# Hybrid layer: SSD scan, forgetting attention and gated feed-forward block

A Trainium2 kernel in Tile, and a series of changes to it. Each change is traced through the code, then its result is given.

The kernel computes one layer over 512 tokens of width 1024: a two-group SSD scan, sixteen-head attention with cumulative forget biases, an output projection added into `x2`, and a gated feed-forward block whose down projection is seven block products. Most weights arrive by `nc.sync` in `wraw`; ScalarE copies them into a high part `wh`, VectorE or GpSimd subtracts to form the low part `wl`, and `mm3` adds three TensorE products in a PSUM bank. The eight PSUM banks are divided into three slots in `pg`, four in `pm` and one in `po`, and SBUF pools are closed and others opened between phases. Tile places every semaphore and gives out slots by tag, while `tc.high_priority` lets the scan and the attention run ahead of the projections written around them.

## The inputs

The reference program's inputs, by name, type and shape:

~~~text
x: float32 [1, 512, 1024]
norm_mix_w: float32 [1, 1024]
w_in: float32 [1, 1024, 5664]
ssd_conv_w: float32 [1, 4, 1536]
ssd_conv_b: float32 [1, 1536]
ssd_dt_bias: float32 [1, 16]
ssd_a_log: float32 [1, 16]
ssd_d: float32 [1, 16]
ssd_norm_w: float32 [1, 1024]
fox_f_bias: float32 [1, 16]
fox_q_norm_w: float32 [1, 64]
fox_k_norm_w: float32 [1, 64]
w_out: float32 [1, 2048, 1024]
norm_ffn_w: float32 [1, 1024]
w_up: float32 [1, 1024, 5632]
ffn_conv_w: float32 [1, 3, 5632]
ffn_conv_b: float32 [1, 5632]
w_down: float32 [1, 2816, 1024]
~~~

## The kernel

This version passes the check below.

~~~python
from contextlib import ExitStack
import concourse.bass as bass
import concourse.tile as tile
from concourse import mybir
from concourse._compat import with_exitstack
from concourse.masks import make_identity
F32 = mybir.dt.float32
F32R = mybir.dt.float32r
AF = mybir.ActivationFunctionType
ALU = mybir.AluOpType
AX = mybir.AxisListType
PSUM = bass.MemoryType.PSUM
P = 128
SEQ = 512
D = 1024
NK = D // P
NTB = SEQ // P
EPS = 1e-6
NEG = -1e30
SSD_HEADS = 16
GROUPS = 2
HPG = SSD_HEADS // GROUPS
FOX_GROUPS = 4
FOX_HPG = 4
HD = 64
D_FF = 2816
NFF = D_FF // P
AHEAD = 2000
WARM = 8
ACT_SQ = (1, 3, 5, 7)
LOW_PART = {
    "feat": "pddddddddp",
    "o0": "d",
    "o2": "d",
    "o4": "pd",
    "o5": "pd",
    "o6": "pd",
    "o7": "pd",
    "qk1": "dppd",
    "qk2": "pppd",
    "qk3": "dddd",
    "v0": "dd",
    "v1": "pd",
    "v2": "pd",
    "v3": "dd",
    "z1": "pdpd",
}
C_MIX, C_SCW, C_SCB, C_FCW, C_FCB, C_QW, C_KW, C_END = 0, 8, 56, 68, 200, 244, 245, 246
@with_exitstack
def tile_hybrid_layer(
    ctx: ExitStack,
    tc: tile.TileContext,
    x: bass.AP,
    xT: bass.AP,
    wdtf: bass.AP,
    wz: bass.AP,
    wxbc: bass.AP,
    wqkv: bass.AP,
    wout: bass.AP,
    wup: bass.AP,
    wdown: bass.AP,
    pcol: bass.AP,
    norm_ffn_w: bass.AP,
    pdtf: bass.AP,
    ftri: bass.AP,
    ssd_norm_w: bass.AP,
    ssd_d: bass.AP,
    out: bass.AP,
):
    nc = tc.nc
    act, dve, pool, pe = nc.scalar, nc.vector, nc.gpsimd, nc.tensor
    cp = ctx.enter_context(tc.tile_pool(name="cp", bufs=1))
    wp = ctx.enter_context(tc.tile_pool(name="wp", bufs=2))
    pg = ctx.enter_context(tc.tile_pool(name="pg", bufs=3, space=PSUM))
    pm = ctx.enter_context(tc.tile_pool(name="pm", bufs=4, space=PSUM))
    po = ctx.enter_context(tc.tile_pool(name="po", bufs=1, space=PSUM))
    dp = ctx.enter_context(tc.tile_pool(name="dp", bufs=1, space=bass.MemoryType.DRAM))
    cs_d = dp.tile([P, P], F32, tag="cs_d", name="cs_d")
    cf_d = dp.tile([16, NTB, P], F32, tag="cf_d", name="cf_d")
    def raw(ap):
        return ap.bitcast(F32)
    taken = {}
    def low_part(key):
        order = LOW_PART.get(key, "p")
        n = taken.get(key, 0)
        taken[key] = n + 1
        return dve if order[n % len(order)] == "d" else pool
    def load_split(src, sub=None):
        r = wp.tile([P, 1024], F32, tag="wraw", name="wraw", bufs=5)
        nc.sync.dma_start(r, src)
        h = wp.tile([P, 1024], F32R, tag="wh", name="wh", bufs=3)
        l = wp.tile([P, 1024], F32R, tag="wl", name="wl", bufs=3)
        act.copy(h, r)
        (sub or dve).tensor_tensor(out=l, in0=r, in1=raw(h), op=ALU.subtract)
        return h, l
    def mm3(o, ah, al, bh, bl, start, stop, grouped=True):
        kw = {} if grouped else {"skip_group_check": True}
        pe.matmul(o, ah, bh, start=start, stop=False, **kw)
        pe.matmul(o, ah, bl, start=False, stop=False, **kw)
        pe.matmul(o, al, bh, start=False, stop=stop, **kw)
    def bank(name="g"):
        return pg.tile([P, 512], F32, tag="g", name=name)
    def mbank(name="m"):
        return pm.tile([P, 512], F32, tag="m", name=name)
    def rsqrt(dst, src, scale, shape):
        dve.tensor_scalar(out=dst, in0=src, scalar1=scale, scalar2=EPS, op0=ALU.mult, op1=ALU.add)
        pool.tensor_tensor(out=dst, in0=dst, in1=mhalf[:, 0 : shape], op=ALU.pow)
    pc = cp.tile([P, C_END], F32, tag="pc", name="pc")
    ident = cp.tile([P, P], F32, tag="ident", name="ident")
    make_identity(nc, ident)
    ones = cp.tile([P, P], F32, tag="ones", name="ones")
    dve.memset(ones, 1.0)
    mhalf = cp.tile([P, 16], F32, tag="mhalf", name="mhalf")
    dve.memset(mhalf, -0.5)
    warm = cp.tile([P, 16], F32, tag="warm", name="warm")
    act.copy(warm, mhalf)
    x2 = cp.tile([P, NTB, D], F32, tag="x2", name="x2")
    def token_scale(rr, bc, ss, diag_pool):
        rsqrt(rr, ss, 1.0 / D, NTB)
        dg = diag_pool.tile([P, NTB, P], F32, tag="diag", name="diag", bufs=1)
        dve.tensor_mul(
            dg, ident[:, None, :].broadcast_to([P, NTB, P]), rr[:, :, None].broadcast_to([P, NTB, P])
        )
        ps = mbank("rbc")
        pe.matmul(ps, ones, dg.rearrange("p a b -> p (a b)"), start=True, stop=True)
        act.copy(bc, ps)
    pxt = ctx.enter_context(tc.tile_pool(name="pxt", bufs=1))
    actx = ExitStack()
    pa = actx.enter_context(tc.tile_pool(name="pa", bufs=1))
    xh = pxt.tile([P, NK, SEQ], F32R, tag="xh", name="xh")
    xl = pxt.tile([P, NK, SEQ], F32R, tag="xl", name="xl")
    R = pa.tile([P, SEQ], F32, tag="R", name="R")
    r = cp.tile([P, NTB], F32, tag="r", name="r")
    rhalf = cp.tile([P, NTB], F32, tag="rhalf", name="rhalf")
    dsk = pa.tile([P, SSD_HEADS], F32, tag="dsk", name="dsk")
    tokS = pa.tile([P, 2, NTB, 32], F32, tag="tokS", name="tokS")
    nacs = pa.tile([P, NTB, SSD_HEADS], F32, tag="nacs", name="nacs")
    eacs = pa.tile([P, NTB, SSD_HEADS], F32, tag="eacs", name="eacs")
    px_ctx = ExitStack()
    px = px_ctx.enter_context(tc.tile_pool(name="px", bufs=1))
    first = [wp.tile([P, 1024], F32R, tag=t, name=t, bufs=3) for t in ("wh", "wl")]
    wdt = px.tile([P, NK, 64], F32R, tag="wdt", name="wdt")
    def load_x(k):
        xr = px.tile([P, SEQ], F32, tag="xr", name="xr", bufs=NK)
        nc.sync.dma_start(xr, xT[k])
        return xr
    def load_first(half):
        c = slice(half * 512, (half + 1) * 512)
        w = px.tile([P, 512], F32, tag="wr", name="wr", bufs=2)
        nc.sync.dma_start(w, wxbc[8][:, c])
        return c, w
    def split_first(c, w):
        act.copy(first[0][:, c], w)
        dve.tensor_tensor(out=first[1][:, c], in0=w, in1=raw(first[0][:, c]), op=ALU.subtract)
    def split_x(k, xr):
        w = pc[:, C_MIX + k : C_MIX + k + 1]
        act.activation(xh[:, k, :], xr, AF.Copy, scale=w)
        dve.scalar_tensor_tensor(
            out=xl[:, k, :], in0=xr, scalar=w, in1=raw(xh[:, k, :]), op0=ALU.mult, op1=ALU.subtract
        )
    def load_dt():
        w = px.tile([P, NK, 32], F32, tag="wdr", name="wdr")
        nc.sync.dma_start(w.rearrange("p k m -> p (k m)"), wdtf)
        act.copy(wdt[:, :, 0:32], w)
        pool.tensor_tensor(out=wdt[:, :, 32:64], in0=w, in1=raw(wdt[:, :, 0:32]), op=ALU.subtract)
    pdt, b0, spin = bank(), bank(), bank()
    for _ in range(WARM):
        pe.matmul(spin[:, :P], ones, ones, start=True, stop=True)
    load_dt()
    sqs = []
    for k in range(NK):
        xr = load_x(k)
        if k == 0:
            nc.sync.dma_start(pc[:, 0:NK], pcol[:, 0:NK])
        split_x(k, xr)
        sq = px.tile([P, SEQ], F32, tag="sq", name="sq", bufs=NK)
        if k in ACT_SQ:
            act.activation(sq, xr, AF.Square)
        else:
            pool.tensor_tensor(out=sq, in0=xr, in1=xr, op=ALU.mult)
        sqs.append(sq)
        if k in (1, 3):
            split_first(*load_first(k // 2))
    for k in range(NK):
        pe.matmul(pdt[:64, :], wdt[:, k, :], xh[:, k, :], start=k == 0, stop=False, skip_group_check=True)
        pe.matmul(pdt[:32, :], wdt[:, k, 0:32], xl[:, k, :], start=False, stop=k == NK - 1, skip_group_check=True)
        c = slice(k * P, (k + 1) * P)
        mm3(b0, first[0][:, c], first[1][:, c], xh[:, k, :], xl[:, k, :], k == 0, k == NK - 1)
    nc.sync.dma_start(pc[:, NK:], pcol[:, NK:])
    qw8 = cp.tile([P, 1], F32, tag="qw8", name="qw8")
    dve.tensor_scalar(out=qw8, in0=pc[:, C_QW : C_QW + 1], scalar1=HD**-0.5, scalar2=None, op0=ALU.mult)
    kw = pc[:, C_KW : C_KW + 1]
    half_w = cp.tile([P, C_FCW], F32, tag="half_w", name="half_w")
    dve.tensor_scalar(out=half_w, in0=pc[:, 0:C_FCW], scalar1=0.5, scalar2=None, op0=ALU.mult)
    def feature_tile(src, o=None):
        h, l = src if isinstance(src, tuple) else load_split(src, sub=low_part("feat"))
        o = bank() if o is None else o
        for k in range(NK):
            mm3(
                o, h[:, k * P : (k + 1) * P], l[:, k * P : (k + 1) * P], xh[:, k, :], xl[:, k, :],
                k == 0, k == NK - 1,
            )
        return o
    second = load_split(wxbc[10], sub=low_part("second"))
    for k in range(1, NK):
        dve.tensor_add(sqs[0], sqs[0], sqs[k])
    with tc.high_priority(AHEAD):
        for tb in range(NTB):
            pe.matmul(spin[:, tb : tb + 1], sqs[0][:, tb * P : (tb + 1) * P], ones[:, 0:1], start=True, stop=True)
        token_scale(r, R, spin[:, 0:NTB], px)
    dve.tensor_scalar(out=rhalf, in0=r, scalar1=0.5, scalar2=None, op0=ALU.mult)
    px_ctx.close()
    def out_proj(pairs, m, halves=(0, 1)):
        for half in halves:
            ws = [load_split(wout[pair, half], sub=low_part("o%d" % pairs[0])) for pair in pairs]
            banks = {}
            for t0 in (0, 2):
                for n, (h, l) in enumerate(ws):
                    for tb in (t0, t0 + 1):
                        s = slice(tb * P, (tb + 1) * P)
                        if n == 0:
                            banks[tb] = bank("po")
                        for j in range(2):
                            k = 2 * n + j
                            c = slice(j * 512, (j + 1) * 512)
                            mm3(
                                banks[tb], m[k][0][:, s], m[k][1][:, s], h[:, c], l[:, c],
                                k == 0, k == 2 * len(pairs) - 1,
                            )
                        if n == len(ws) - 1:
                            dst = x2[:, tb, half * 512 : (half + 1) * 512]
                            dve.tensor_add(dst, banks[tb], dst)
    pss_ctx = ExitStack()
    pss = pss_ctx.enter_context(tc.tile_pool(name="pss", bufs=1, reuse_waits="tile"))
    def tmp(tag, name):
        return pss.tile([P, 512], F32, tag=tag, name=name, bufs=4 if tag == "t" else 2)
    def dt_f():
        v = cp.tile([P, 3], F32, tag="v", name="v")
        nc.sync.dma_start(v, pdtf)
        carry = pss.tile([P, P], F32, tag="yt", name="carry", bufs=2)
        nc.sync.dma_start(carry, ftri)
        sgn = v[:, 0:1]
        sb = cp.tile([P, 1], F32, tag="sb", name="sb")
        dve.tensor_mul(sb, sgn, v[:, 1:2])
        mv = cp.tile([P, 1], F32, tag="mv", name="mv")
        act.activation(mv, v[:, 2:3], AF.Exp)
        dve.tensor_scalar(out=mv, in0=mv, scalar1=-1.0, scalar2=None, op0=ALU.mult)
        def pdtile(name):
            tags = {"u": "y", "e": "y", "den": "state", "q": "yt", "ser": "xdt", "ad": "state", "cs": "xdt"}
            return tmp(tags[name], name)[:, :P]
        u = pdtile("u")
        e = pdtile("e")
        for c in range(NTB):
            s, rows = slice(c * P, (c + 1) * P), slice(c * 32, (c + 1) * 32)
            act.copy(u[rows], pdt[32:64, s])
            dve.tensor_add(u[rows], pdt[0:32, s], u[rows])
            dve.tensor_mul(u[rows], u[rows], R[rows, s])
        dve.tensor_scalar(out=u, in0=u, scalar1=sgn, scalar2=sb, op0=ALU.mult, op1=ALU.add)
        dve.scalar_tensor_tensor(out=e, in0=u, scalar=-1.0, in1=u, op0=ALU.mult, op1=ALU.min)
        act.activation(e, e, AF.Exp)
        den = pdtile("den")
        dve.tensor_scalar(out=den, in0=e, scalar1=2.0, scalar2=None, op0=ALU.add)
        dve.reciprocal(den, den)
        dve.tensor_mul(e, e, den)
        q = pdtile("q")
        dve.tensor_mul(q, e, e)
        ser = pdtile("ser")
        dve.tensor_scalar(out=ser, in0=q, scalar1=1.0 / 17, scalar2=None, op0=ALU.mult)
        for n in (15, 13, 11, 9, 7, 5, 3):
            dve.scalar_tensor_tensor(out=ser, in0=ser, scalar=1.0 / n, in1=q, op0=ALU.add, op1=ALU.mult)
        dve.scalar_tensor_tensor(out=ser, in0=ser, scalar=1.0, in1=e, op0=ALU.add, op1=ALU.mult)
        dve.tensor_scalar(out=u, in0=u, scalar1=0.0, scalar2=None, op0=ALU.max)
        dve.scalar_tensor_tensor(out=ser, in0=ser, scalar=2.0, in1=u, op0=ALU.mult, op1=ALU.add)
        ad = pdtile("ad")
        dve.tensor_scalar(out=ad, in0=ser, scalar1=mv, scalar2=None, op0=ALU.mult)
        cs = pdtile("cs")
        dve.tensor_tensor_scan(out=cs, data0=ones, data1=ad, initial=0.0, op0=ALU.mult, op1=ALU.add)
        pt = mbank("pt")
        pe.matmul(pt[:, 256:257], carry, cs[:, P - 1 : P], start=True, stop=True)
        dve.tensor_scalar(out=cs, in0=cs, scalar1=pt[:, 256:257], scalar2=None, op0=ALU.add)
        nc.sync.dma_start(cs_d, cs)
        for c in range(NTB):
            nc.sync.dma_start(cf_d[:, c, :], cs[c * 32 + 16 : (c + 1) * 32, :])
        for j, t in enumerate((ser, cs)):
            pe.transpose(pt[:, j * P : (j + 1) * P], t, ident)
        dve.tensor_copy(tokS.rearrange("p a b c -> p (a b c)"), pt[:, 0:256])
        dve.tensor_scalar(out=nacs, in0=tokS[:, 1, :, 0:16], scalar1=-1.0, scalar2=None, op0=ALU.mult)
        act.activation(eacs, tokS[:, 1, :, 0:16], AF.Exp)
        nc.sync.dma_start(dsk, ssd_d[0:1, :].to_broadcast([P, SSD_HEADS]))
    def token_block(src, key="tb"):
        tiles = [bank("pq") for _ in range(2)]
        for kh in range(2):
            h, l = load_split(src[kh], sub=low_part(key))
            for b in range(2):
                for j in range(4):
                    k = 4 * kh + j
                    for c in range(2):
                        tb = 2 * b + c
                        s = slice(tb * P, (tb + 1) * P)
                        mm3(
                            tiles[b][:, c * 256 : (c + 1) * 256], xh[:, k, s], xl[:, k, s],
                            h[:, j * 256 : (j + 1) * 256], l[:, j * 256 : (j + 1) * 256],
                            k == 0 and c == 0, k == NK - 1, grouped=False,
                        )
        return tiles
    def ssd_proj(g):
        x_tok = [pss.tile([P, 512], F32, tag="x_tok", name="x_tok", bufs=7) for _ in range(NTB)]
        bT = pss.tile([P, SEQ], F32, tag="bT", name="bT", bufs=2)
        cT = pss.tile([P, SEQ], F32, tag="cT", name="cT", bufs=2)
        b_tok = pss.tile([P, NTB, P], F32, tag="b_tok", name="b_tok", bufs=2)
        gz = [pss.tile([P, 512], F32, tag="gz", name="gz", bufs=6) for _ in range(NTB)]
        for j in [8 + g, 10 + g] + list(range(4 * g, 4 * g + 4)):
            o = early.pop(j, None) or feature_tile(wxbc[j])
            xp = tmp("t", "xp")
            dve.tensor_mul(xp, o, R)
            dst = bT if j in (8, 9) else cT if j > 9 else tmp("t", "xs")
            cw = C_SCW + 4 * j
            act.activation(
                dst, xp, AF.Identity, scale=half_w[:, cw + 3 : cw + 4], bias=half_w[:, C_SCB + j : C_SCB + j + 1]
            )
            for s in range(1, 4):
                dve.scalar_tensor_tensor(
                    out=dst[:, s:], in0=xp[:, : SEQ - s], scalar=half_w[:, cw + 3 - s : cw + 4 - s], in1=dst[:, s:],
                    op0=ALU.mult, op1=ALU.add,
                )
            act.activation(xp, dst, AF.Tanh)
            dve.scalar_tensor_tensor(out=dst, in0=xp, scalar=1.0, in1=dst, op0=ALU.add, op1=ALU.mult)
            if j < 10:
                t = po.tile([P, 512], F32, tag="o", name="xT")
                for c in range(NTB):
                    pe.transpose(t[:, c * P : (c + 1) * P], dst[:, c * P : (c + 1) * P], ident)
                tv = t.rearrange("p (c f) -> p c f", c=NTB)
                if j < 8:
                    jj = j - 4 * g
                    for c in range(NTB):
                        act.copy(x_tok[c][:, jj * P : (jj + 1) * P], tv[:, c, :])
                else:
                    act.copy(b_tok, tv)
        for half in range(2):
            tiles = token_block(wz[2 * g + half], "z%d" % g)
            for tb in range(NTB):
                o = tiles[tb // 2][:, (tb % 2) * 256 : (tb % 2 + 1) * 256]
                dst = gz[tb][:, half * 256 : (half + 1) * 256]
                th = pss.tile([P, 256], F32, tag="th", name="th", bufs=2)
                act.activation(dst, o, AF.Copy, scale=rhalf[:, tb : tb + 1])
                act.activation(th, o, AF.Tanh, scale=rhalf[:, tb : tb + 1])
                dve.scalar_tensor_tensor(out=dst, in0=th, scalar=1.0, in1=dst, op0=ALU.add, op1=ALU.mult)
        return x_tok, bT, cT, b_tok, gz
    def heads(ap):
        return ap.rearrange("p (h d) -> p h d", h=HPG)
    def per_head(ap):
        return ap[:, :, None].broadcast_to([P, HPG, HD])
    def ssd_scan(g, x_tok, bT, cT, b_tok, gz):
        mh = pa.tile([P, 4, SEQ], F32R, tag="msh", name="msh")
        ml = pa.tile([P, 4, SEQ], F32R, tag="msl", name="msl")
        hs = slice(g * HPG, (g + 1) * HPG)
        nwb = pss.tile([P, 512], F32, tag="nwb", name="nwb", bufs=1)
        nc.sync.dma_start(nwb, ssd_norm_w[0:1, g * 512 : (g + 1) * 512].to_broadcast([P, 512]))
        state = None
        for c in range(NTB):
            s = slice(c * P, (c + 1) * P)
            sc = pss.tile([P, HPG, P], F32, tag="sc", name="sc", bufs=2)
            nc.sync.dma_start(sc, cs_d[None, c * 32 + g * HPG : c * 32 + (g + 1) * HPG, :].to_broadcast([P, HPG, P]))
            last = sc[:, :, P - 1]
            xdt = pss.tile([P, 512], F32, tag="xdt", name="xdt", bufs=2)
            pool.tensor_tensor(out=heads(xdt), in0=heads(x_tok[c]), in1=per_head(tokS[:, 0, c, hs]), op=ALU.mult)
            if c < NTB - 1:
                dte = pss.tile([P, 2, HPG], F32, tag="dte", name="dte", bufs=2)
                dve.tensor_sub(dte[:, 0, :], last, tokS[:, 1, c, hs])
                dve.tensor_copy(dte[:, 1, :], last)
                act.activation(dte, dte, AF.Exp)
            pool.affine_select(
                out=sc, in_=sc, pattern=[[0, HPG], [1, P]], compare_op=ALU.is_ge, fill=NEG, base=0,
                channel_multiplier=-1,
            )
            for h in range(HPG):
                act.activation(sc[:, h, :], sc[:, h, :], AF.Exp, bias=nacs[:, c, g * HPG + h : g * HPG + h + 1])
            cb = mbank("cb")
            pe.matmul(cb[:, :P], bT[:, s], cT[:, s], start=True, stop=True)
            dve.tensor_mul(sc, sc, cb[:, None, :P].broadcast_to([P, HPG, P]))
            yd = mbank("yd")
            for h in range(HPG):
                pe.matmul(yd[:, h * HD : (h + 1) * HD], sc[:, h, :], xdt[:, h * HD : (h + 1) * HD], start=True, stop=True)
            y = tmp("y", "y")
            pool.tensor_tensor(out=heads(y), in0=heads(x_tok[c]), in1=per_head(dsk[:, hs]), op=ALU.mult)
            dve.tensor_add(y, yd, y)
            if c > 0:
                yo = mbank("yo")
                pe.matmul(yo, cT[:, s], state, start=True, stop=True)
                t = tmp("yt", "yt")
                dve.tensor_mul(heads(t), heads(yo), per_head(eacs[:, c, hs]))
                dve.tensor_add(y, y, t)
            if c < NTB - 1:
                dve.tensor_mul(heads(xdt), heads(xdt), per_head(dte[:, 0, :]))
                st = mbank("st")
                pe.matmul(st, b_tok[:, c, :], xdt, start=True, stop=True)
                new = pss.tile([P, 512], F32, tag="state", name="state", bufs=2)
                if state is None:
                    dve.tensor_copy(new, st)
                else:
                    pool.tensor_tensor(out=heads(new), in0=heads(state), in1=per_head(dte[:, 1, :]), op=ALU.mult)
                    dve.tensor_add(new, st, new)
                state = new
            dve.tensor_mul(y, y, gz[c])
            ss = pss.tile([P, 1], F32, tag="ss", name="ss", bufs=2)
            t = tmp("yt", "yt")
            act.activation(t, y, AF.Square, accum_out=ss)
            rsqrt(ss, ss, 1.0 / 512, 1)
            dve.scalar_tensor_tensor(
                out=y, in0=y, scalar=ss, in1=nwb, op0=ALU.mult, op1=ALU.mult
            )
            tp = mbank("yT")
            for j in range(4):
                pe.transpose(tp[:, j * P : (j + 1) * P], y[:, j * P : (j + 1) * P], ident)
            tv = tp.rearrange("p (j f) -> p j f", j=4)
            act.copy(mh[:, :, s], tv)
            dve.tensor_sub(ml[:, :, s], tv, raw(mh[:, :, s]))
        return [(mh[:, j, :], ml[:, j, :]) for j in range(4)]
    pq_ctx = ExitStack()
    def qk_proj(gi, t):
        tiles = token_block(wqkv[gi, t], "qk%d" % gi)
        tok = pa.tile([P, NTB, 256], F32, tag="tok", name="tok", bufs=4)
        ms = pa.tile([P, 16], F32, tag="ms", name="ms", bufs=2)
        for tb in range(NTB):
            o = tiles[tb // 2][:, (tb % 2) * 256 : (tb % 2 + 1) * 256]
            act.activation(tok[:, tb, :], o, AF.Copy, scale=r[:, tb : tb + 1])
            sq = pa.tile([P, 256], F32, tag="sq", name="sq", bufs=2)
            act.activation(sq, o, AF.Square, scale=r[:, tb : tb + 1])
            dve.tensor_reduce(
                out=ms[:, tb * 4 : tb * 4 + 4], in_=sq.rearrange("p (a b) -> p a b", b=HD), op=ALU.add, axis=AX.X
            )
        rsqrt(ms, ms, 1.0 / HD, 16)
        tv = tok.rearrange("p t (h d) -> p (t h) d", d=HD)
        dve.tensor_mul(tv, tv, ms[:, :, None].broadcast_to([P, 16, HD]))
        return tok
    def v_proj(gi):
        tiles = token_block(wqkv[gi, 2], "v%d" % gi)
        v = pa.tile([P, NTB, 4, 2 * HD], F32R, tag="v", name="v", bufs=2)
        for tb in range(NTB):
            c = (tb % 2) * 256
            o = tiles[tb // 2][:, c : c + 256].rearrange("p (h d) -> p h d", d=HD)
            act.activation(v[:, tb, :, 0:HD], o, AF.Copy, scale=r[:, tb : tb + 1])
            dve.scalar_tensor_tensor(
                out=v[:, tb, :, HD:], in0=o, scalar=r[:, tb : tb + 1], in1=raw(v[:, tb, :, 0:HD]),
                op0=ALU.mult, op1=ALU.subtract,
            )
        return v
    LO, HI = slice(0, HD), slice(HD, P)
    HALVES = ((LO, HI), (HI, LO))
    QOFF = (0, 128, 384, 768)
    def fox_qk(pair, tq, tk):
        qs = [pf.tile([P, SEQ], F32R, tag="qs", name="qs", bufs=4) for _ in range(2)]
        ks = [pf.tile([P, 2, SEQ], F32R, tag="ks", name="ks", bufs=4) for _ in range(2)]
        pr = pair % 2
        for tok, w in ((tk, kw), (tq, qw8)):
            t = mbank("qkT")
            for tb in range(NTB):
                pe.transpose(t[:, tb * P : (tb + 1) * P], tok[:, tb, pr * P : (pr + 1) * P], ident)
            for hd, (own, other) in enumerate(HALVES):
                src, sw = t[own, :], w[own]
                if tok is tq:
                    h, l = qs[hd][own, :], qs[hd][other, :]
                else:
                    h, l = ks[hd][own, 0, :], ks[hd][own, 1, :]
                act.activation(h, src, AF.Copy, scale=sw)
                dve.scalar_tensor_tensor(out=l, in0=src, scalar=sw, in1=raw(h), op0=ALU.mult, op1=ALU.subtract)
                if tok is tk:
                    nc.sync.dma_start(raw(ks[hd][other, :, :]), raw(ks[hd][own, :, :]))
        osum = pf.tile([P, SEQ], F32, tag="osum", name="osum", bufs=2)
        return qs, ks, osum
    def fox_probs(head, qs, ks):
        cum = pf.tile([P, SEQ], F32, tag="cum", name="cum", bufs=2)
        nc.sync.dma_start(
            cum, cf_d.rearrange("h c t -> h (c t)")[head : head + 1, :].to_broadcast([P, SEQ])
        )
        nm = pf.tile([P, NTB], F32, tag="nm", name="nm", bufs=2)
        sm = pf.tile([P, NTB], F32, tag="sm", name="sm", bufs=2)
        bias = pf.tile([P, 1280], F32, tag="bias", name="bias", bufs=2)
        prob = pf.tile([P, 1280], F32, tag="prob", name="prob", bufs=2)
        for qb in range(NTB):
            n = (qb + 1) * P
            b = bias[:, QOFF[qb] : QOFF[qb] + n]
            edge = tokS[:, 1, qb, 16 + head : 17 + head]
            if qb == 0:
                act.activation(b, cum[:, :n], AF.Identity, scale=-1.0, bias=edge)
            else:
                (dve if qb == 2 else pool).tensor_scalar(
                    out=b, in0=cum[:, :n], scalar1=-1.0, scalar2=edge, op0=ALU.mult, op1=ALU.add
                )
            pool.affine_select(
                out=b[:, n - P :], in_=b[:, n - P :], pattern=[[-1, P]], compare_op=ALU.is_ge, fill=NEG, base=0,
                channel_multiplier=1,
            )
        for qb in range(NTB):
            n = (qb + 1) * P
            b = bias[:, QOFF[qb] : QOFF[qb] + n]
            p = prob[:, QOFF[qb] : QOFF[qb] + n]
            sps = mbank("S")
            qst = qs[:, qb * P : (qb + 1) * P]
            pe.matmul(sps[:, :n], qst, ks[:, 0, :n], start=True, stop=False)
            pe.matmul(sps[:, :n], qst, ks[:, 1, :n], start=False, stop=True)
            dve.tensor_tensor_reduce(
                out=p, in0=sps[:, :n], in1=b, scale=-1.0, scalar=-NEG, op0=ALU.add, op1=ALU.min,
                accum_out=nm[:, qb : qb + 1],
            )
            act.activation(p, p, AF.Exp, scale=-1.0, bias=nm[:, qb : qb + 1], accum_out=sm[:, qb : qb + 1])
        dve.reciprocal(sm, sm)
        for qb in range(NTB):
            p = prob[:, QOFF[qb] : QOFF[qb] + (qb + 1) * P]
            dve.tensor_scalar(out=p, in0=p, scalar1=sm[:, qb : qb + 1], scalar2=None, op0=ALU.mult)
        return prob
    def fox_values(head, prob, v, osum):
        lh = head % 4
        own, other = HALVES[head % 2]
        where = {}
        for n, kbs in enumerate(((0,), (1, 3), (2,))):
            w = sum(SEQ - kb * P for kb in kbs)
            t = mbank("pT")
            ph = pf.tile([P, w], F32R, tag="ph%d" % n, name="ph", bufs=2 if n == 0 else 1)
            pl = pf.tile([P, w], F32R, tag="pl%d" % n, name="pl", bufs=2 if n == 0 else 1)
            w = 0
            for kb in kbs:
                where[kb] = (ph, pl, w)
                for qb in range(kb, NTB):
                    o = QOFF[qb] + kb * P
                    pe.transpose(t[:, w : w + P], prob[:, o : o + P], ident)
                    w += P
            act.copy(ph, t[:, :w])
            dve.tensor_sub(pl, t[:, :w], raw(ph))
        o = po.tile([P, 512], F32, tag="o", name="o")
        for kb in range(NTB):
            ph, pl, w = where[kb]
            s = slice(w, w + SEQ - kb * P)
            cols = o[:, kb * P :]
            if kb < NTB - 1:
                passes = ((P, slice(0, P), ph), (HD, slice(0, HD), pl))
            else:
                passes = ((HD, slice(0, HD), ph), (HD, slice(HD, P), ph), (HD, slice(0, HD), pl))
            for n, (m, vc, pt) in enumerate(passes):
                pe.matmul(
                    cols[:m], v[:, kb, lh, vc], pt[:, s], start=kb == 0 and n == 0, stop=kb == NTB - 1,
                    skip_group_check=True,
                )
        act.copy(osum[own, :], o[other, :])
        dve.tensor_add(osum[own, :], o[own, :], osum[own, :])
        if head % 2 == 0:
            return None
        mh = pf.tile([P, SEQ], F32R, tag="mfh", name="mfh", bufs=2)
        ml = pf.tile([P, SEQ], F32R, tag="mfl", name="mfl", bufs=2)
        act.copy(mh, osum)
        dve.tensor_sub(ml, osum, raw(mh))
        return mh, ml
    def urgent():
        return tc.high_priority(AHEAD)
    early = {8: b0, 10: feature_tile(second), 0: feature_tile(wxbc[0], po.tile([P, 512], F32, tag="o", name="j0"))}
    dt_f()
    st0 = ssd_proj(0)
    with urgent():
        m0 = ssd_scan(0, *st0)
    for tb in range(NTB):
        nc.sync.dma_start(x2[:, tb, :], x[tb * P : (tb + 1) * P, :])
    st1 = ssd_proj(1)
    out_proj((0, 1), m0)
    with urgent():
        m1 = ssd_scan(1, *st1)
    qk, vs = {}, {}
    def project(g):
        qk[g] = [qk_proj(g, 0), qk_proj(g, 1)]
    def project_v(g):
        vs[g] = v_proj(g)
    project(0)
    project_v(0)
    pss_ctx.close()
    pf_ctx = ExitStack()
    pf = pf_ctx.enter_context(tc.tile_pool(name="pf", bufs=1, reuse_waits="tile"))
    pairs, probs, mf = {}, {}, []
    def start_pair(p):
        with urgent():
            pairs[p] = fox_qk(p, *qk[p // 2])
    def start_head(n):
        qs, ks, _ = pairs[n // 2]
        with urgent():
            probs[n] = fox_probs(n, qs[n % 2], ks[n % 2])
    def end_head(n):
        with urgent():
            m = fox_values(n, probs.pop(n), vs[n // 4], pairs[n // 2][2])
        if m is not None:
            mf.append(m)
    fillers = {
        0: ["q1"], 3: ["v1"], 4: ["q2", "v2"], 5: ["o0"], 8: ["q3"], 9: ["a0", "o1"], 10: ["v3"], 12: ["o2"],
        15: ["a1"],
    }
    def fill(name):
        if name[0] == "a":
            out_proj((2, 3), m1, halves=(int(name[1:]),))
        elif name[0] == "q":
            project(int(name[1:]))
        elif name[0] == "v":
            project_v(int(name[1:]))
        else:
            g = int(name[1:])
            out_proj((4 + g,), mf[2 * g : 2 * g + 2])
    start_pair(0)
    start_head(0)
    start_head(1)
    for n in range(16):
        for f in fillers.get(n, ()):
            fill(f)
        if n % 2 == 0 and n < 14:
            start_pair(n // 2 + 1)
        end_head(n)
        if n + 2 < 16:
            start_head(n + 2)
    out_proj((7,), mf[6:8])
    hh = pxt.tile([P, NK, SEQ], F32R, tag="xh", name="hh")
    hl = pxt.tile([P, NK, SEQ], F32R, tag="xl", name="hl")
    nw = pa.tile([P, D], F32, tag="tok", name="nw", bufs=4)
    nc.sync.dma_start(nw, norm_ffn_w.to_broadcast([P, D]))
    for half in range(2):
        c = slice(half * 512, (half + 1) * 512)
        ks = slice(half * 4, half * 4 + 4)
        for tb in range(NTB):
            s = slice(tb * P, (tb + 1) * P)
            with urgent():
                xw = pa.tile([P, 512], F32, tag="tok", name="xw", bufs=4)
                (dve if (half, tb) == (1, 3) else pool).tensor_tensor(out=xw, in0=x2[:, tb, c], in1=nw[:, c], op=ALU.mult)
                t = mbank("hT")
                for j in range(4):
                    pe.transpose(t[:, j * P : (j + 1) * P], xw[:, j * P : (j + 1) * P], ident)
                tv = t.rearrange("p (j f) -> p j f", j=4)
                act.copy(hh[:, ks, s], tv)
                dve.tensor_sub(hl[:, ks, s], tv, raw(hh[:, ks, s]))
    pf_ctx.close()
    actx.close()
    pb = ctx.enter_context(tc.tile_pool(name="pb", bufs=1, reuse_waits="tile"))
    NH = NFF // 2
    HT = SEQ // 2
    N1, N2 = slice(0, 512), slice(512, 1024)
    def operand(slot=None):
        if slot is None:
            hl_ = [pb.tile([P, NH, HT], F32R, tag=t, name=t, bufs=2) for t in ("oh", "ol")]
            return hl_[0], hl_[1]
        pair_ = [pxt.tile([P, NK, SEQ], F32R, tag=t, name="o" + t) for t in ("xh", "xl")]
        return tuple(
            t.rearrange("p a b -> p (a b)")[:, 0 : NH * HT].rearrange("p (a b) -> p a b", b=HT) for t in pair_
        )
    a11, a12 = operand(), operand()
    a22 = pb.tile([P, NH, HT], F32, tag="a22", name="a22")
    S1, S2, S3, S4 = [pb.tile([P, NH, HT], F32, tag="S%d" % n, name="sum%d" % n) for n in (1, 2, 3, 4)]
    r2 = pb.tile([P, NTB], F32, tag="r2", name="r2")
    ss = pb.tile([P, NTB], F32, tag="ss", name="ss")
    UNITS = [(k, min(k + 2, NH)) for k in range(0, NH, 2)]
    B11, B12, B21, B22 = 0, 1, 2, 3
    def part(q, u):
        return wdown[q, :, UNITS[u][0] * 512 : UNITS[u][1] * 512]
    def load_unit(q, u):
        rw = wp.tile([P, 1024], F32, tag="wraw", name="wraw", bufs=5)
        nc.sync.dma_start(rw[:, 0 : (UNITS[u][1] - UNITS[u][0]) * 512], part(q, u))
        return rw
    def split_unit(u, src):
        n = (UNITS[u][1] - UNITS[u][0]) * 512
        h = wp.tile([P, 1024], F32R, tag="wh", name="wh", bufs=3)
        l = wp.tile([P, 1024], F32R, tag="wl", name="wl", bufs=3)
        act.copy(h[:, :n], src[:, :n])
        dve.tensor_tensor(out=l[:, :n], in0=src[:, :n], in1=raw(h[:, :n]), op=ALU.subtract)
        return h, l
    pu_ctx = ExitStack()
    pu = pu_ctx.enter_context(tc.tile_pool(name="pu", bufs=1, reuse_waits="tile"))
    R2 = pu.tile([P, SEQ], F32, tag="R2", name="R2")
    def up_proj(fs, cuts):
        ws = [load_split(wup[f]) for f in fs]
        os = [bank("up") for _ in fs]
        w = SEQ // cuts
        for cut in range(cuts):
            s = slice(cut * w, (cut + 1) * w)
            for o, (h, l) in zip(os, ws):
                for k in range(NK):
                    ks = slice(k * P, (k + 1) * P)
                    mm3(
                        o[:, s], h[:, ks], l[:, ks], hh[:, k, s], hl[:, k, s], k == 0 and cut == 0, k == NK - 1,
                        grouped=cuts == 1,
                    )
        return os
    early = up_proj((0, NFF), 2)
    for tb in range(NTB):
        junk = pu.tile([P, D], F32, tag="junk", name="junk", bufs=2)
        act.activation(junk, x2[:, tb, :], AF.Square, accum_out=ss[:, tb : tb + 1])
    token_scale(r2, R2, ss, pu)
    def split_into(o, src, lo, hi):
        act.copy(o[0][:, lo:hi, :], src[:, lo:hi, :])
        dve.tensor_sub(o[1][:, lo:hi, :], src[:, lo:hi, :], raw(o[0][:, lo:hi, :]))
    def gated(j):
        both = []
        for part in range(2):
            f = part * NFF + j
            o = early[part] if j == 0 else up_proj((f,), 1)[0]
            xp = pu.tile([P, SEQ], F32, tag="up", name="up", bufs=3)
            dve.tensor_mul(xp, o, R2)
            a = pu.tile([P, SEQ], F32, tag="ua", name="ua", bufs=5)
            cw = C_FCW + 3 * f
            act.activation(a, xp, AF.Identity, scale=pc[:, cw + 2 : cw + 3], bias=pc[:, C_FCB + f : C_FCB + f + 1])
            for s in range(1, 3):
                dve.scalar_tensor_tensor(
                    out=a[:, s:], in0=xp[:, : SEQ - s], scalar=pc[:, cw + 2 - s : cw + 3 - s], in1=a[:, s:],
                    op0=ALU.mult, op1=ALU.add,
                )
            both.append(a)
        act.activation(both[0], both[0], AF.Silu)
        return both
    def sums(j, g, k, val):
        g1, g2 = g[:, 0:HT], g[:, HT:]
        pool.tensor_tensor(out=k, in0=k, in1=val, op=ALU.mult)
        k1, k2 = k[:, 0:HT], k[:, HT:]
        act.copy(a12[0][:, j, :], k1)
        dve.tensor_sub(a12[1][:, j, :], k1, raw(a12[0][:, j, :]))
        act.copy(a22[:, j, :], k2)
        pool.tensor_tensor(out=S1[:, j, :], in0=g2, in1=k2, op=ALU.subtract)
        pool.tensor_tensor(out=S2[:, j, :], in0=S1[:, j, :], in1=g1, op=ALU.subtract)
        pool.tensor_tensor(out=S4[:, j, :], in0=k1, in1=S2[:, j, :], op=ALU.add)
    for j in range(NH):
        g, val = gated(j)
        pool.tensor_tensor(out=g, in0=g, in1=val, op=ALU.mult)
        act.copy(a11[0][:, j, :], g[:, 0:HT])
        dve.tensor_sub(a11[1][:, j, :], g[:, 0:HT], raw(a11[0][:, j, :]))
        pool.tensor_tensor(out=S3[:, j, :], in0=g[:, 0:HT], in1=g[:, HT:], op=ALU.subtract)
        k, val = gated(j + NH)
        if j < NH - 1:
            sums(j, g, k, val)
    ready = [split_unit(u, load_unit(B11, u)) for u in range(3)]
    sums(NH - 1, g, k, val)
    pu_ctx.close()
    pt_ = ctx.enter_context(tc.tile_pool(name="pt", bufs=1, reuse_waits="tile"))
    T = [pt_.tile([P, 512 * (b - a)], F32, tag="T%d" % a, name="T%d" % a) for a, b in UNITS]
    def fresh(q, u):
        nc.sync.dma_start(T[u], part(q, u))
    def gather(q, u):
        nc.gpsimd.dma_start(T[u], part(q, u), accum_op=ALU.add)
    Y, Z, X1, X2 = (
        [mbank("Y") for _ in range(2)], [mbank("Z") for _ in range(2)], [bank("X") for _ in range(2)], None
    )
    ADD, SUB = ALU.add, ALU.subtract
    PRODUCTS = (
        (B11, None, Y, True, ((0, 0, ADD, False),)),
        (B21, None, X1, True, ((0, 0, ADD, True),)),
        (None, S1, Z, True, ((2, 512, ADD, False),)),
        (None, S2, Y, False, ((0, 512, SUB, False),)),
        (None, a22, X2, True, ((2, 0, ADD, False),)),
        (None, S3, Y, False, ((2, 0, ADD, True), (2, 512, SUB, True))),
        (B22, S4, Z, False, ((0, 512, ADD, True),)),
    )
    def next_sum(n, u):
        if n == 0:
            fresh(B11, u)
            gather(B12, u)
        elif n in (2, 3):
            gather(B22 if n == 2 else B21, u)
        elif n == 4:
            fresh(B22, u)
            gather(B12, u)
    ops = [a11, a12]
    for n, (quarter, _, tiles, start, adds) in enumerate(PRODUCTS):
        nxt = PRODUCTS[n + 1][1] if n + 1 < len(PRODUCTS) else None
        if nxt is not None:
            ops.append(operand(1 if n % 3 == 1 else None))
        tiles = [bank("X") for _ in range(2)] if tiles is None else tiles
        lhs = ops[n]
        final = n == len(PRODUCTS) - 1
        held = []
        for u, (lo, hi) in enumerate(UNITS):
            if n == 0 and u < len(ready):
                h, l = ready[u]
            else:
                h, l = split_unit(u, T[u] if quarter is None else load_unit(quarter, u))
            next_sum(n, u)
            if nxt is not None and u in (1, 2, 3):
                split_into(ops[n + 1], nxt, 4 * (u - 1), min(4 * u, NH))
            held.append((lo, hi, h, l))
            if u == len(UNITS) - 2:
                continue
            todo = [(k, i, b) for b in held for k in range(b[0], b[1]) for i in range(2)]
            held = []
            if u == len(UNITS) - 1:
                todo.sort(key=lambda t: t[1])
            for k, i, (lo_, _, h_, l_) in todo:
                c = slice((k - lo_) * 512, (k - lo_ + 1) * 512)
                s = slice(i * P, (i + 1) * P)
                mm3(
                    tiles[i], lhs[0][:, k, s], lhs[1][:, k, s], h_[:, c], l_[:, c], start and k == 0, k == NH - 1,
                    grouped=False,
                )
                if k == NH - 1:
                    for row, col, op, done in adds:
                        tb = row + i
                        cuts = 2 if final and i == 1 else 1
                        w = 512 // cuts
                        for cut in range(cuts):
                            c = slice(cut * w, (cut + 1) * w)
                            oc = slice(col + cut * w, col + (cut + 1) * w)
                            dve.tensor_tensor(out=x2[:, tb, oc], in0=x2[:, tb, oc], in1=tiles[i][:, c], op=op)
                            if done:
                                nc.sync.dma_start(out[tb * P : (tb + 1) * P, oc], x2[:, tb, oc])
def _feature(w, np):
    k, n = w.shape
    return np.ascontiguousarray(w.reshape(k // 128, 128, n // 128, 128).transpose(2, 1, 0, 3)).reshape(n // 128, 128, k)
def _pairs(w, np):
    k, n = w.shape
    return np.ascontiguousarray(w.reshape(k // 256, 2, 128, n // 512, 512).transpose(0, 3, 2, 1, 4)).reshape(
        k // 256, n // 512, 128, 1024
    )
def _lay_out(i, np):
    w_in = i["w_in"][0]
    x = i["x"][0]
    def cols(v):
        return v.reshape(-1, 128).T
    def taps(v):
        t, n = v.shape
        return v.reshape(t, n // 128, 128).transpose(2, 1, 0).reshape(128, -1)
    dt, f = w_in[:, 2560:2576], w_in[:, 5648:5664]
    dtf = np.concatenate([dt, f], axis=1)
    qw, kw = i["fox_q_norm_w"][0], i["fox_k_norm_w"][0]
    pcol = np.concatenate(
        [
            cols(i["norm_mix_w"][0]), taps(i["ssd_conv_w"][0]), cols(i["ssd_conv_b"][0]),
            taps(i["ffn_conv_w"][0]), cols(i["ffn_conv_b"][0]), np.concatenate([qw, qw])[:, None],
            np.concatenate([kw, kw])[:, None],
        ],
        axis=1,
    )
    db, fb, al = i["ssd_dt_bias"][0], i["fox_f_bias"][0], i["ssd_a_log"][0]
    one = np.ones(16, np.float32)
    rows = [np.concatenate([one, -one]), np.concatenate([db, fb]), np.concatenate([al, np.zeros_like(al)])]
    pdtf = np.tile(np.stack(rows, axis=1), (4, 1))
    ftri = np.kron(np.triu(np.ones((4, 4), np.float32), 1), np.diag(np.repeat(np.float32([0, 1]), 16)))
    return {
        "x": x,
        "xT": x.T.reshape(8, 128, 512),
        "wdtf": dtf.reshape(8, 128, 32).transpose(1, 0, 2).reshape(128, 256),
        "wz": w_in[:, 0:1024].reshape(2, 4, 128, 4, 256).transpose(3, 0, 2, 1, 4).reshape(4, 2, 128, 1024),
        "wxbc": _feature(w_in[:, 1024:2560], np),
        "wqkv": w_in[:, 2576:5648].reshape(2, 4, 128, 3, 4, 256).transpose(4, 3, 0, 2, 1, 5).reshape(4, 3, 2, 128, 1024),
        "wout": _pairs(i["w_out"][0], np),
        "wup": _feature(i["w_up"][0], np),
        "wdown": i["w_down"][0].reshape(2, 11, 128, 2, 512).transpose(0, 3, 2, 1, 4).reshape(4, 128, 5632),
        "pcol": pcol,
        "norm_ffn_w": i["norm_ffn_w"],
        "pdtf": pdtf,
        "ftri": ftri,
        "ssd_norm_w": i["ssd_norm_w"],
        "ssd_d": i["ssd_d"],
    }
def kernel(**inputs):
    import numpy as _np
    import concourse.bacc as _bacc
    from concourse.bass_utils import run_bass_kernel_spmd as _run
    nc = _bacc.Bacc("TRN2", target_bir_lowering=False, num_devices=1, dynamic_dma_scratch_size=1024)
    arrays, args = {}, {}
    laid = _lay_out({k: _np.asarray(v) for k, v in inputs.items()}, _np)
    for name, a in laid.items():
        a = _np.ascontiguousarray(a)
        arrays[f"in_{name}_dram"] = a
        args[name] = nc.dram_tensor(f"in_{name}_dram", a.shape, mybir.dt.from_np(a.dtype), kind="ExternalInput").ap()
    o = nc.dram_tensor("out_0_dram", (SEQ, D), F32, kind="ExternalOutput").ap()
    with tile.TileContext(nc, schedule_with_timeline_sim=True) as tc:
        tile_hybrid_layer(tc, **args, out=o)
    res = _run(nc, [arrays], core_ids=[0])
    return res.results[0]["out_0_dram"].reshape(1, SEQ, D)
~~~

## The check

Each version is built for the chip and then run in the instruction-level simulator with its race detector on. The run must end, and the outputs must be finite and agree with the reference within bounds. A version can fail by a data race (a PSUM bank conflict among them), a semaphore race, a deadlock, NaN or inf, wrong values, a read of memory that it has not written, or a refusal by the build. The simulator fills memory that was never written with NaN and refuses most reads of bytes that still belong to an earlier tile. Tile gives a tile its slot at its first write; tiles of one tag take their slots in the order in which the code first writes them, while other ready work may be reordered; a deadlock over slots is found when the kernel is built.

## Change 1, to the kernel above

~~~diff
--- before.py
+++ after.py
@@ -510,7 +510,7 @@
             dve.tensor_scalar(out=p, in0=p, scalar1=sm[:, qb : qb + 1], scalar2=None, op0=ALU.mult)
         return prob
     def fox_values(head, prob, v, osum):
-        lh = head % 4
+        lh = head % 2
         own, other = HALVES[head % 2]
         where = {}
         for n, kbs in enumerate(((0,), (1, 3), (2,))):
~~~

The change makes `fox_values` compute `lh` as `head % 2` instead of `head % 4`, leaving `v_proj` and `vs[n // 4]` as they were. Two things are to be checked: whether `v[:, kb, lh, vc]` selects the value columns of the head that `prob` belongs to, and whether the halves of `o` added into `osum[own, :]` belong to that same head.

`v_proj` builds one tile per group, `[P, NTB, 4, 2 * HD]`. Its third axis comes from `rearrange("p (h d) -> p h d", d=HD)` over 256 columns, so it numbers the four heads of the group 0 to 3. `end_head(n)` passes the whole group as `vs[n // 4]`, so `lh` alone picks the head. `fox_probs(n, ...)` built `prob` from `qs[n % 2]` of pair `n // 2` and the forget row of head `n`. With `head % 2`, the heads of a group get planes 0, 1, 0, 1. The third and fourth heads therefore weight the values of the first and second, and planes 2 and 3 are never read by the matmuls of `fox_values`. That is eight of the sixteen heads.

`own` and `other` depend on `head % 2`, and both halves of `o` are partial sums built from the same `v[:, kb, lh, vc]`. Their sum lands in the right half of `osum`, but with the wrong head's values. It passes through `mf[1]`, `mf[3]`, `mf[5]` and `mf[7]` into `out_proj` and `x2`. Every index stays in bounds, so the kernel ends with wrong outputs.

Verdict: it gives wrong values.

Result: the version gave wrong values.

~~~text
output 0 (1, 512, 1024): relative error 6.150e-01 (under 2e-2 is asked for); farthest at (0, 142, 826): 14.372623443603516 for -26.058645248413086
~~~

## Change 2, to the kernel above

~~~diff
--- before.py
+++ after.py
@@ -30,11 +30,10 @@
 ACT_SQ = (1, 3, 5, 7)
 LOW_PART = {
     "feat": "pddddddddp",
-    "o0": "d",
-    "o2": "d",
+    "o0": "dp",
+    "o2": "dp",
     "o4": "pd",
     "o5": "pd",
-    "o6": "pd",
     "o7": "pd",
     "qk1": "dppd",
     "qk2": "pppd",
@@ -88,8 +87,8 @@
     def load_split(src, sub=None):
         r = wp.tile([P, 1024], F32, tag="wraw", name="wraw", bufs=5)
         nc.sync.dma_start(r, src)
-        h = wp.tile([P, 1024], F32R, tag="wh", name="wh", bufs=3)
-        l = wp.tile([P, 1024], F32R, tag="wl", name="wl", bufs=3)
+        h = wp.tile([P, 1024], F32R, tag="wh", name="wh")
+        l = wp.tile([P, 1024], F32R, tag="wl", name="wl")
         act.copy(h, r)
         (sub or dve).tensor_tensor(out=l, in0=r, in1=raw(h), op=ALU.subtract)
         return h, l
@@ -138,7 +137,7 @@
     eacs = pa.tile([P, NTB, SSD_HEADS], F32, tag="eacs", name="eacs")
     px_ctx = ExitStack()
     px = px_ctx.enter_context(tc.tile_pool(name="px", bufs=1))
-    first = [wp.tile([P, 1024], F32R, tag=t, name=t, bufs=3) for t in ("wh", "wl")]
+    first = [wp.tile([P, 1024], F32R, tag=t, name=t) for t in ("wh", "wl")]
     wdt = px.tile([P, NK, 64], F32R, tag="wdt", name="wdt")
     def load_x(k):
         xr = px.tile([P, SEQ], F32, tag="xr", name="xr", bufs=NK)
@@ -213,23 +212,16 @@
     def out_proj(pairs, m, halves=(0, 1)):
         for half in halves:
             ws = [load_split(wout[pair, half], sub=low_part("o%d" % pairs[0])) for pair in pairs]
-            banks = {}
-            for t0 in (0, 2):
+            for tb in range(NTB):
+                s = slice(tb * P, (tb + 1) * P)
+                o = bank("po")
                 for n, (h, l) in enumerate(ws):
-                    for tb in (t0, t0 + 1):
-                        s = slice(tb * P, (tb + 1) * P)
-                        if n == 0:
-                            banks[tb] = bank("po")
-                        for j in range(2):
-                            k = 2 * n + j
-                            c = slice(j * 512, (j + 1) * 512)
-                            mm3(
-                                banks[tb], m[k][0][:, s], m[k][1][:, s], h[:, c], l[:, c],
-                                k == 0, k == 2 * len(pairs) - 1,
-                            )
-                        if n == len(ws) - 1:
-                            dst = x2[:, tb, half * 512 : (half + 1) * 512]
-                            dve.tensor_add(dst, banks[tb], dst)
+                    for j in range(2):
+                        k = 2 * n + j
+                        c = slice(j * 512, (j + 1) * 512)
+                        mm3(o, m[k][0][:, s], m[k][1][:, s], h[:, c], l[:, c], k == 0, k == 2 * len(pairs) - 1)
+                dst = x2[:, tb, half * 512 : (half + 1) * 512]
+                dve.tensor_add(dst, o, dst)
     pss_ctx = ExitStack()
     pss = pss_ctx.enter_context(tc.tile_pool(name="pss", bufs=1, reuse_waits="tile"))
     def tmp(tag, name):
@@ -435,15 +427,16 @@
         return tok
     def v_proj(gi):
         tiles = token_block(wqkv[gi, 2], "v%d" % gi)
-        v = pa.tile([P, NTB, 4, 2 * HD], F32R, tag="v", name="v", bufs=2)
-        for tb in range(NTB):
-            c = (tb % 2) * 256
-            o = tiles[tb // 2][:, c : c + 256].rearrange("p (h d) -> p h d", d=HD)
-            act.activation(v[:, tb, :, 0:HD], o, AF.Copy, scale=r[:, tb : tb + 1])
-            dve.scalar_tensor_tensor(
-                out=v[:, tb, :, HD:], in0=o, scalar=r[:, tb : tb + 1], in1=raw(v[:, tb, :, 0:HD]),
-                op0=ALU.mult, op1=ALU.subtract,
-            )
+        v = [pa.tile([P, NTB, 2, 2 * HD], F32R, tag="v", name="v", bufs=4) for _ in range(2)]
+        for pr in range(2):
+            for tb in range(NTB):
+                c = (tb % 2) * 256 + pr * P
+                o = tiles[tb // 2][:, c : c + P].rearrange("p (h d) -> p h d", d=HD)
+                act.activation(v[pr][:, tb, :, 0:HD], o, AF.Copy, scale=r[:, tb : tb + 1])
+                dve.scalar_tensor_tensor(
+                    out=v[pr][:, tb, :, HD:], in0=o, scalar=r[:, tb : tb + 1], in1=raw(v[pr][:, tb, :, 0:HD]),
+                    op0=ALU.mult, op1=ALU.subtract,
+                )
         return v
     LO, HI = slice(0, HD), slice(HD, P)
     HALVES = ((LO, HI), (HI, LO))
@@ -510,7 +503,7 @@
             dve.tensor_scalar(out=p, in0=p, scalar1=sm[:, qb : qb + 1], scalar2=None, op0=ALU.mult)
         return prob
     def fox_values(head, prob, v, osum):
-        lh = head % 4
+        lh = head % 2
         own, other = HALVES[head % 2]
         where = {}
         for n, kbs in enumerate(((0,), (1, 3), (2,))):
@@ -560,7 +553,8 @@
     for tb in range(NTB):
         nc.sync.dma_start(x2[:, tb, :], x[tb * P : (tb + 1) * P, :])
     st1 = ssd_proj(1)
-    out_proj((0, 1), m0)
+    for pair in range(2):
+        out_proj((pair,), m0[2 * pair : 2 * pair + 2])
     with urgent():
         m1 = ssd_scan(1, *st1)
     qk, vs = {}, {}
@@ -583,16 +577,15 @@
             probs[n] = fox_probs(n, qs[n % 2], ks[n % 2])
     def end_head(n):
         with urgent():
-            m = fox_values(n, probs.pop(n), vs[n // 4], pairs[n // 2][2])
+            m = fox_values(n, probs.pop(n), vs[n // 4][n % 4 // 2], pairs[n // 2][2])
         if m is not None:
             mf.append(m)
-    fillers = {
-        0: ["q1"], 3: ["v1"], 4: ["q2", "v2"], 5: ["o0"], 8: ["q3"], 9: ["a0", "o1"], 10: ["v3"], 12: ["o2"],
-        15: ["a1"],
-    }
+    fillers = {0: ["q1"], 3: ["v1"], 4: ["q2", "v2"], 5: ["o0"], 8: ["q3"], 9: ["a", "o1"], 10: ["v3"], 12: ["o2"], 15: ["b"]}
     def fill(name):
-        if name[0] == "a":
-            out_proj((2, 3), m1, halves=(int(name[1:]),))
+        if name == "a":
+            out_proj((2,), m1[0:2])
+        elif name == "b":
+            out_proj((3,), m1[2:4])
         elif name[0] == "q":
             project(int(name[1:]))
         elif name[0] == "v":
@@ -657,10 +650,13 @@
         rw = wp.tile([P, 1024], F32, tag="wraw", name="wraw", bufs=5)
         nc.sync.dma_start(rw[:, 0 : (UNITS[u][1] - UNITS[u][0]) * 512], part(q, u))
         return rw
+    turn = [0]
     def split_unit(u, src):
         n = (UNITS[u][1] - UNITS[u][0]) * 512
-        h = wp.tile([P, 1024], F32R, tag="wh", name="wh", bufs=3)
-        l = wp.tile([P, 1024], F32R, tag="wl", name="wl", bufs=3)
+        where = pb if turn[0] % 3 == 2 else wp
+        turn[0] += 1
+        h = where.tile([P, 1024], F32R, tag="wh", name="wh")
+        l = where.tile([P, 1024], F32R, tag="wl", name="wl")
         act.copy(h[:, :n], src[:, :n])
         dve.tensor_tensor(out=l[:, :n], in0=src[:, :n], in1=raw(h[:, :n]), op=ALU.subtract)
         return h, l
~~~

The change gives `wh` and `wl` the pool's default count, sends every third `split_unit` to `pb`, splits `v` by head pair, and runs `out_proj` one pair at a time. Two things are to be checked: whether each `wh` and `wl` slot is released before a later first write needs it, and whether `vs[n // 4][n % 4 // 2]` with `lh` names the right head.

`wp` has `bufs=2`, so `wh` and `wl` have two slots each, freed by the subtraction and the `mm3` matmuls. The `wxbc[0]` split needs the slot of `first`, freed by the matmuls into `b0`. `token_block` writes its second split after the first one's matmuls, `out_proj` holds one split per half, and `up_proj((0, NFF), 2)` holds exactly two.

A product has six units, so `turn[0] % 3 == 2` falls on units 2 and 5. `ready` holds units 0 and 1 in `wp` and unit 2 in the single `pb` slot. Units 3 and 4 follow units 0 and 1, and unit 5 follows unit 2, whose matmuls are already written. Unit 4 waits for unit 5, which uses the other pool. The 8,192 bytes gone from `wp` reappear in `pb`.

`v[pr]` takes columns from `(tb % 2) * 256 + pr * P`, heads `2 * pr` and `2 * pr + 1`. `n % 4 // 2` picks `pr` and `lh` the plane. Of four `v` slots, group 2 reuses group 0's after `end_head(3)`, and group 3 reuses group 1's after `end_head(7)`.

Verdict: it passes the check.

Result: the version passed the check.

## Change 3, to the kernel above

~~~diff
--- before.py
+++ after.py
@@ -32,10 +32,9 @@
     "feat": "pddddddddp",
     "o0": "d",
     "o2": "d",
-    "o4": "pd",
-    "o5": "pd",
-    "o6": "pd",
-    "o7": "pd",
+    "o4": "d",
+    "o6": "d",
+    "o7": "d",
     "qk1": "dppd",
     "qk2": "pppd",
     "qk3": "dddd",
~~~

The change sets the `LOW_PART` entries `o4`, `o6` and `o7` to `"d"` and removes `o5`, which then takes the default in `low_part`. Two things are to be checked: whether the engine returned for each key can perform the subtraction into `l` from its operands, and whether the new engine queues still let `wraw`, `wh` and `wl` slots be released in order.

`low_part` reads `LOW_PART.get(key, "p")`. Each of these keys is asked for twice, once per half, so `o4`, `o6` and `o7` give `dve` both times and `o5` gives `pool` both times. The operands `r`, `raw(h)` and `l` are `[P, 1024]` tiles of `wp`, 4-byte elements in SBUF from partition 0. The Trainium skill (PSUM — Partial Sum Buffer) keeps GpSimd out of PSUM, and no operand lies there. Both engines can form the difference, and `taken` counts by key, so no other key shifts.

If the slots are released in the order written, a `wh` or `wl` tile waits for the one three requests back. For the second half of `o4` that is the first split of filler `v2`, whose matmuls are written before `v2`'s second split. With one pair per call, each half's matmuls and `dve.tensor_add` lines precede the next `load_split`. `wraw` has five slots, freed by `act.copy` and the subtraction, which wait on no later load. Every holder thus depends only on work written earlier, and Tile orders the subtraction between `act.copy(h, r)` and the matmuls that read `l`, on either queue.

Verdict: it passes the check.

Result: the version passed the check.

## Change 4, to the kernel above

~~~diff
--- before.py
+++ after.py
@@ -138,7 +138,7 @@
     eacs = pa.tile([P, NTB, SSD_HEADS], F32, tag="eacs", name="eacs")
     px_ctx = ExitStack()
     px = px_ctx.enter_context(tc.tile_pool(name="px", bufs=1))
-    first = [wp.tile([P, 1024], F32R, tag=t, name=t, bufs=3) for t in ("wh", "wl")]
+    first = [wp.tile([P, 1024], F32R, tag=t, name=t) for t in ("wh", "wl")]
     wdt = px.tile([P, NK, 64], F32R, tag="wdt", name="wdt")
     def load_x(k):
         xr = px.tile([P, SEQ], F32, tag="xr", name="xr", bufs=NK)
~~~

The change drops `bufs=3` from the two `first` tiles, so they take the default of `wp`, while the other `wh` and `wl` requests keep three. Two things are to be checked: whether Tile accepts requests of one tag with differing `bufs`, and whether the resulting slots let `first`, `second` and the `wxbc[0]` split be written and released without a circular wait.

`wp` is opened with `bufs=2`, and the changed list asks for `wp.tile([P, 1024], F32R, tag=t, name=t)` with tags `wh` and `wl`. These are the first requests of both tags, so each tag is set up with two slots. `load_dt`, `load_x` and `load_first` take their tiles from `px`, so the next request is in `second = load_split(wxbc[10], sub=low_part("second"))`. There `wraw` asks for 5, its only count so far, and then `h` asks for tag `wh` with `bufs=3`. Tiles of one tag share one set of slots. Differing sizes can be met by the largest tile, but the set has a single slot count, and here it is requested as 2 and as 3. The build refuses the request for `h`. The request for `l` carries the same conflict on `wl`, but it stands one line later.

The slot order itself holds no circle. `first` is freed by the `mm3` matmuls into `b0`, and `second` by `feature_tile(second)`; neither needs the `wxbc[0]` split. That order is never reached, since the tile request fails while the kernel is being traced.

Verdict: the build refuses it.

Result: the version was refused by the build.

~~~text
AssertionError: In a pool, same tags must have the same bufs, align_bytes and offset, but bufs 3 != 2 or align_bytes 32 != 32 or offset None != None for wh
  line 864, in kernel: tile_hybrid_layer(tc, **args, out=o)
  line 204, in tile_hybrid_layer: second = load_split(wxbc[10], sub=low_part("second"))
  line 91, in load_split: h = wp.tile([P, 1024], F32R, tag="wh", name="wh", bufs=3)
~~~

## Change 5, on top of change 2

~~~diff
--- before.py
+++ after.py
@@ -137,7 +137,7 @@
     eacs = pa.tile([P, NTB, SSD_HEADS], F32, tag="eacs", name="eacs")
     px_ctx = ExitStack()
     px = px_ctx.enter_context(tc.tile_pool(name="px", bufs=1))
-    first = [wp.tile([P, 1024], F32R, tag=t, name=t) for t in ("wh", "wl")]
+    first = [wp.tile([P, 1024], F32R, tag=t, name=t, bufs=3) for t in ("wh", "wl")]
     wdt = px.tile([P, NK, 64], F32R, tag="wdt", name="wdt")
     def load_x(k):
         xr = px.tile([P, SEQ], F32, tag="xr", name="xr", bufs=NK)
~~~

The change adds `bufs=3` to the two `first` tiles, while the `wh` and `wl` requests in `load_split` and `split_unit` keep the default of their pool. Two things are to be checked: whether Tile accepts requests of one tag with differing `bufs`, and whether the slots that result for `wh` and `wl` fit in SBUF beside every pool open with `wp`.

The changed list asks `wp` for tags `wh` and `wl` with `bufs=3`, and these are the first requests of both tags. In the version it starts from, `load_split` writes `h = wp.tile([P, 1024], F32R, tag="wh", name="wh")` with no count, so it takes the pool's `bufs=2`. The first such call after `first` is `second = load_split(wxbc[10], sub=low_part("second"))`; its `wraw` request, `bufs=5`, is consistent. One tag of one pool is one set of slots with one count, and `wh` is now asked for with 3 and then 2. The build refuses at `h`, before the same conflict on `wl` one line below.

Space never comes to be judged. Three slots would put `wp` at 45,056 bytes per partition. Beside `cp` 19,008, `pxt` 32,768, `pb` 109,632 (with its own `wh` and `wl`) and `pu` 28,672, that is 235,136 against the 229,376 of SBUF. This second fault belongs to pools opened far below. The request inside `load_split` is traced first, so the conflict in counts ends the build.

Verdict: the build refuses it.

Result: the version was refused by the build.

~~~text
AssertionError: In a pool, same tags must have the same bufs, align_bytes and offset, but bufs 2 != 3 or align_bytes 32 != 32 or offset None != None for wh
  line 860, in kernel: tile_hybrid_layer(tc, **args, out=o)
  line 203, in tile_hybrid_layer: second = load_split(wxbc[10], sub=low_part("second"))
  line 90, in load_split: h = wp.tile([P, 1024], F32R, tag="wh", name="wh")
~~~
